# A change to a kernel

A Trainium2 kernel in Tile. Each change is traced through the code before it is run; then its result is given, and at the end why.

## The inputs

From the reference program:

~~~python
D_MODEL = 1024
BATCH = 1
SEQ = 1024
DEPTH = 1
GRID_W = 64
CTX_LEN = 256
FF_HALF = 2816
F_GROUPS = 4
F_GROUP_DIM = 128
F_WIDTH = F_GROUPS * F_GROUP_DIM
M_HEADS = 4
M_HEAD_DIM = 256
M_WIDTH = M_HEADS * M_HEAD_DIM
CONV_K = 3
CHUNK = 128
N_ADA = 9
EPS = 1e-6
COL_F = 0
COL_Q = COL_F + F_WIDTH
COL_K = COL_Q + M_WIDTH
COL_V = COL_K + M_WIDTH
COL_O = COL_V + M_WIDTH
COL_GATES = COL_O + M_WIDTH
COL_BR = COL_GATES + 4 * M_HEADS
IN_WIDTH = COL_BR + 2 * D_MODEL
kernel_name = "hybrid_fourier_mlstm_dit_layer"
_drawn_inputs = setup_inputs
def setup_inputs(seed: int = 0) -> dict:
    key = jax.random.key(seed)
    ks = jax.random.split(key, 20)
    nrm = lambda k, shape, s: jax.random.normal(k, shape, jnp.float32) * s
    D = D_MODEL
    b_in = nrm(ks[10], (DEPTH, IN_WIDTH), 0.02)
    f_bias = jnp.linspace(3.0, 6.0, M_HEADS, dtype=jnp.float32)
    b_in = b_in.at[:, COL_GATES + M_HEADS:COL_GATES + 2 * M_HEADS].add(f_bias)
    b_in = b_in.at[:, COL_GATES + 3 * M_HEADS:COL_GATES + 4 * M_HEADS].add(f_bias)
    return {
        "x": nrm(ks[0], (BATCH, SEQ, D), 1.0),
        "c": nrm(ks[1], (BATCH, D), 1.0),
        "ctx": nrm(ks[2], (BATCH, CTX_LEN, D), 1.0),
        "c_ctx": nrm(ks[3], (D,), 1.0),
        "w_ada": nrm(ks[4], (DEPTH, D, N_ADA * D), D ** -0.5),
        "b_ada": nrm(ks[5], (DEPTH, N_ADA * D), 0.02),
        "norm_g": 1.0 + nrm(ks[6], (DEPTH, 6, D), 0.05),
        "w13_a": nrm(ks[7], (DEPTH, D, 2 * FF_HALF), D ** -0.5),
        "w2_a": nrm(ks[8], (DEPTH, FF_HALF, D), FF_HALF ** -0.5),
        "w_in": nrm(ks[9], (DEPTH, D, IN_WIDTH), D ** -0.5),
        "b_in": b_in,
        "conv_w": nrm(ks[11], (DEPTH, CONV_K, 2 * M_WIDTH), CONV_K ** -0.5),
        "conv_b": nrm(ks[12], (DEPTH, 2 * M_WIDTH), 0.02),
        "head_g": 1.0 + nrm(ks[13], (DEPTH, M_WIDTH), 0.05),
        "w_four": nrm(ks[14], (DEPTH, F_WIDTH, D), F_WIDTH ** -0.5),
        "w_mproj": nrm(ks[15], (DEPTH, M_WIDTH, D), M_WIDTH ** -0.5),
        "w_out": nrm(ks[16], (DEPTH, D, D), D ** -0.5),
        "w13_b": nrm(ks[17], (DEPTH, D, 2 * FF_HALF), D ** -0.5),
        "w2_b": nrm(ks[18], (DEPTH, FF_HALF, D), FF_HALF ** -0.5),
    }
def setup_inputs(seed=0):
    import zlib
    import numpy as np
    out = dict(_drawn_inputs(seed))
    spreads = {}
    factors = {'ctx': 3.633, 'conv_b': 8.0, 'head_g': 3.81}
    for name, (base, spread) in spreads.items():
        noise = np.random.default_rng([zlib.crc32(name.encode()), seed]).standard_normal(out[name].shape)
        drawn = base * np.exp(spread * noise) if base else spread * noise
        out[name] = __import__('jax').numpy.asarray(drawn.astype(out[name].dtype))
    for name, factor in factors.items():
        out[name] = (out[name] * factor).astype(out[name].dtype)
    return out
~~~

## The kernel

This version passes the check below. Parts that the changes do not touch are left out, as marked.

~~~python
import math
from collections import deque
from contextlib import ExitStack
import numpy as np
import concourse.bass as bass
import concourse.tile as tile
from concourse import mybir
F32 = mybir.dt.float32
F32R = mybir.dt.float32r
AF = mybir.ActivationFunctionType
ALU = mybir.AluOpType
P = 128
D = 1024
ND = D // P
SEQ = 1024
CTX = 256
TB = 512
NB = SEQ // TB
FF = 2816
NF = FF // P
HEADS = 4
DH = 256
# ... lines 23 to 28 left out
class Kernel:
    def __init__(self, tc, es, a, out):
        self.tc, self.nc, self.a, self.out = tc, tc.nc, a, out
        pool = lambda name, **kw: es.enter_context(tc.tile_pool(name=name, bufs=1, **kw))
        self.sb = pool("sb")
        self.ps = pool("ps", space=bass.MemoryType.PSUM)
        self.dr = pool("dr", space=bass.MemoryType.DRAM)
        self.n = 0
        self.bg = deque()
        self.ahead = deque()
# ... lines 39 to 44 stand in the diff
        while self.deferred:
            self.deferred.popleft()[1]()
    def tick(self, part):
        for d in self.deferred:
# ... lines 49 to 54 stand in the diff
                next(self.bg[0])
                self.credit -= 1.0
            except StopIteration:
                self.bg.popleft()
    def drain(self):
        self.flush()
        while self.bg:
            for _ in self.bg.popleft():
                pass
            self.flush()
    def later(self, *gens, rate=1.0):
        self.bg.extend(gens)
        self.rate = rate
    def name(self, s):
        self.n += 1
        return f"{s}_{self.n}"
    def const(self, shape, name, dt=F32):
        return self.sb.tile(shape, dt, tag=name, name=name)
    SLOTS = {"u": 16, "g": 36, "st": 4, "m": 4, "o": 8, "t": 3, "b": 2, "rb": 2, "acc": 1, "ld": 2, "wa": 2}
    def slot(self, tag, dt=F32, shape=None):
        t = self.sb.tile([P, SLOT], dt, tag=tag, bufs=self.SLOTS[tag], name=self.name(tag))
        return t if shape is None else t[:, :shape]
    def s512(self, tag, dt=F32):
        return self.slot(tag, dt)[:, :TB]
    def mm(self):
# ... lines 80 to 87 stand in the diff
        return self.sb.tile(shape, dt, tag=name, bufs=bufs, name=self.name(name))
    def wload(self, srcs):
        raw = self.sb.tile([P, 1024], F32, tag="wr", bufs=3, name=self.name("wr"))
        a = srcs[0].shape[1]
        o = 0
        for x in srcs:
            b = x.shape[2]
            self.nc.sync.dma_start(raw[:, : a * sum(y.shape[2] for y in srcs)].rearrange(
                "p (a b) -> p a b", a=a)[:, :, o : o + b], x)
            o += b
        return raw
    def wunit(self, src):
        nc = self.nc
        srcs = src if isinstance(src, list) else [src]
        a = srcs[0].shape[1]
        bs = [x.shape[2] for x in srcs]
        raw = self.ahead.popleft() if self.ahead else self.wload(srcs)
        hi = self.sb.tile([P, 1024], F32R, tag="wh", bufs=3, name=self.name("wh"))
        lo = self.sb.tile([P, 1024], F32R, tag="wl", bufs=3, name=self.name("wl"))
        rv, hv, lv = (t[:, : a * sum(bs)].rearrange("p (a b) -> p a b", a=a) for t in (raw, hi, lo))
        nc.scalar.copy(hv, rv)
        nc.vector.tensor_tensor(lv, rv, hv.bitcast(F32), op=ALU.subtract)
        return hv, lv
    def split_act(self, hi, lo, src):
        self.nc.scalar.copy(hi, src)
        self.nc.vector.tensor_tensor(lo, src, hi.bitcast(F32), op=ALU.subtract)
    def mm3(self, out, st, mv, first, last):
        sh, sl = st
        mh, ml = mv
        mul = self.nc.tensor.matmul
        mul(out, sh, mh, start=first, stop=False)
        mul(out, sh, ml, start=False, stop=False)
        mul(out, sl, mh, start=False, stop=last)
    def setup(self):
# ... lines 122 to 134 left out
        def rows(parts, n, name, eng):
            t = self.s512("ld")
            r0 = 0
            for src in parts:
                src = src.rearrange("(r c) -> r c", c=P)
# ... lines 140 to 144 left out
            col = self.const([P, n], name)
# ... lines 146 to 150 left out
        self.sc = self.const([P, ND, 2], "sc")
        nc.scalar.activation(self.sc[:, :, 0], ca[:, 0:8], AF.Silu)
        nc.scalar.activation(self.sc[:, :, 1], ca[:, 8:16], AF.Silu)
        self.rows = rows
# ... lines 155 to 157 left out
    def setup_rest(self):
        nc, a = self.nc, self.a
        flat = lambda x: x.rearrange("a b -> (a b)")
        rows = self.rows
# ... lines 162 to 180 left out
    def ada_first(self):
        nc = self.nc
        w = self.a["w_ada"][0]
        for hf in range(2):
            for ch in (1, 0):
                c0 = ch * D + hf * TB
                pt = self.mm()
                for k in range(ND):
                    t = self.s512("g")
                    nc.sync.dma_start(t, w[k * P : (k + 1) * P, c0 : c0 + TB])
                    nc.tensor.matmul(pt[:2, :], self.sc[:, k, :], t, start=k == 0, stop=k == ND - 1)
                row = self.s512("t")
                nc.scalar.copy(row[:2, :], pt[:2, :])
                self.ada_cols(row, (0, 1), ch, hf)
            if hf == 0:
                w13 = self.a["w13_a"][0].rearrange("(k p) c -> p k c", p=P)
# ... lines 197 to 210 stand in the diff
                        if k == 0:
                            nc.vector.tensor_scalar_mul(acc[s], t, self.sc[:, k, s : s + 1])
                        else:
                            nc.vector.scalar_tensor_tensor(acc[s], t, self.sc[:, k, s : s + 1], acc[s],
                                                           op0=ALU.mult, op1=ALU.add)
# ... lines 216 to 227 stand in the diff
        nc = self.nc
        pc = self.aux()
        for d in range(4):
            nc.tensor.transpose(pc[:, 2 * d : 2 * d + 2], row[:2, d * P : (d + 1) * P], self.ident[:2, :2])
        j = slice(ch * 8 + hf * 4, ch * 8 + hf * 4 + 4)
        pv = pc[:, :8].rearrange("p (d s) -> p d s", s=2)
        for s in streams:
            nc.vector.tensor_tensor(self.ada[s][:, j], pv[:, :, s], self.b_ada[:, j], op=ALU.add)
    def pre(self, s, i, halves=(0, 1)):
        nc = self.nc
        key = ("pre", s, i)
        if key not in self.sgl:
            self.sgl[key] = self.const([P, ND], f"pre{s}{i}")
        t = self.sgl[key]
        ada, g = self.ada[s], self.norm_g
        o, n = 4 * halves[0], 4 * len(halves)
        nc.vector.scalar_tensor_tensor(
            t[:, o : o + n], ada[:, (3 * i + 1) * 8 + o : (3 * i + 1) * 8 + o + n], 1.0,
            g[:, 2 * i * 8 + o : 2 * i * 8 + o + n], op0=ALU.add, op1=ALU.mult)
        return t, ada[:, 3 * i * 8 : 3 * i * 8 + 8]
# ... lines 248 to 261 left out
    def rows_bcast(self, rstd, n):
        pt = self.aux()
        for j in range(n):
            self.nc.tensor.matmul(pt[:, j * P : (j + 1) * P], rstd[:, j : j + 1].to_broadcast([P, P]), self.ident,
                                  start=True, stop=True)
        return pt[:, : n * P]
    def sumsq(self, tiles, T, out, name=None):
        nc = self.nc
        acc = self.slot("acc")[:, :T]
        for d in range(ND):
            if d == 0:
                nc.scalar.activation(acc, tiles[d], AF.Square)
            else:
                sq = self.slot("b")[:, :T]
                nc.scalar.activation(sq, tiles[d], AF.Square)
                nc.vector.tensor_tensor(acc, acc, sq, op=ALU.add)
            yield
        n = T // P
        pt = self.aux()
        for j in range(n):
# ... lines 282 to 288 stand in the diff
        ssq = self.small([P, 16], "x_ssq")
        tiles = [self.slot("o")[:, :T] for _ in range(ND)] if keep else []
        for j0 in range(0, n, 2):
# ... lines 292 to 301 stand in the diff
            for d0 in range(0, ND, 2):
                pt = self.aux("qc" if d0 % 4 else "aux")
                for i in range(2):
                    for j in range(2):
                        o = i * 256 + j * P
                        c = ((d0 + i) % 4) * P
                        nc.tensor.transpose(pt[:, o : o + P], xs[j, d0 // 4][:, c : c + P], self.ident)
                pv = pt.rearrange("p (i t) -> p i t", i=2)
                tok = slice(j0 * P, (j0 + 2) * P)
                if keep:
# ... lines 312 to 318 stand in the diff
                yield
        tot = self.small([P, 16], "x_tot")
        sv = ssq[:, : 2 * n].rearrange("p (j h) -> p j h", h=2)
        nc.vector.tensor_tensor(tot[:, :n], sv[:, :, 0], sv[:, :, 1], op=ALU.add)
        out += [xT, self.rstd_of(tot[:, :n], n, D, f"rx_{name}"), tiles]
    def spill(self, scr, tiles):
        for d, t in enumerate(tiles):
            self.nc.sync.dma_start(scr[d * P : (d + 1) * P, :], t)
            yield
    def prenorm(self, tiles, rstd, T, s, i, u, stages=None):
        nc = self.nc
        hi, lo = u
        pt = self.rows_bcast(rstd[0], T // P)
        rb = self.slot("rb")[:, :T]
        nc.scalar.copy(rb, pt)
        if stages is None:
            sc, sh = self.pre(s, i)
        for d in range(ND):
            if stages is not None and d % 4 == 0:
                hf = next(stages)
                sc, sh = self.pre(s, i, (hf,))
# ... lines 340 to 343 left out
            nc.scalar.activation(hi[d], t, AF.Identity, bias=sh[:, d : d + 1])
            nc.vector.scalar_tensor_tensor(lo[d], t, sh[:, d : d + 1], hi[d].bitcast(F32),
                                           op0=ALU.add, op1=ALU.subtract)
    def reload(self, scr, T, c0=0):
        def f(d):
            t = self.slot("ld")[:, :T]
            self.nc.gpsimd.dma_start(t, scr[d * P : (d + 1) * P, c0 : c0 + T])
            return t
        return f
    def new_u(self, tag="u"):
# ... lines 354 to 380 stand in the diff
        for dp in range(ND // 2):
            pd = [self.mm(), self.mm()]
            for k0 in range(0, nk, 4):
                wh, wl = self.wunit(w[:, k0 : min(k0 + 4, nk), dp * 256 : (dp + 1) * 256])
# ... lines 385 to 393 stand in the diff
                res.append(o)
        return res
    def gain(self, s, i):
        if ("post", s, i) not in self.sgl:
            self.sgl["post", s, i] = self.post(s, i)
        return self.sgl["post", s, i]
    def residual(self, o, T, s, i, base, scr=None, c0=0, r=None, name=None):
# ... lines 401 to 405 left out
        sg = self.gain(s, i)
        pt = self.rows_bcast(q[0], T // P)
        rb = self.slot("rb")[:, :T]
# ... lines 409 to 418 left out
    def ffn_ctx_in(self, w13, uh, ul):
# ... lines 420 to 422 left out
        for c in range(6):
# ... lines 424 to 428 left out
            for k0 in range(0, ND, 2):
                cols = [h * FF + c * 512 for h in range(2)]
# ... lines 431 to 435 left out
                for h, src in enumerate(units):
                    ww = self.wunit(src)
# ... lines 438 to 445 left out
            for tt in range(2):
                pa = halves[0][tt][:, :wid]
                pb = halves[1][tt][:, :wid] if c < 5 else halves[0][tt][:, 256:512]
                sil = self.s512("t")
# ... lines 450 to 454 left out
    def ctx_turn(self, gt, n, g):
        nc = self.nc
        for f2 in range(n):
# ... lines 458 to 464 left out
            gh, gl = self.s512(tag, F32R), self.s512(tag, F32R)
# ... lines 466 to 468 left out
    def ffn_ctx_out(self, w2, g):
        nc = self.nc
        w = w2.rearrange("(k p) c -> p k c", p=P)
        pd = [[self.mm(), self.mm()], [self.mm(), self.mm()]]
        for k in range(NF):
            wh, wl = self.wunit(w[:, k : k + 1, :])
# ... lines 475 to 483 left out
        for tt in range(2):
            for h in range(2):
                o = self.s512("o")
                nc.vector.tensor_copy(o, pd[tt][h])
                junk = self.s512("b")
# ... lines 489 to 496 left out
        rstd = self.rstd_of(tot[:, :2], 2, D)
        for tt in range(2):
# ... lines 499 to 502 left out
        sg = self.gain(1, 0)
# ... lines 504 to 536 left out
        for tt in range(ntt):
            sinks(tt, ps[tt])
    def bias_row(self, col, tag="rb"):
# ... lines 540 to 544 left out
        def sink(tt, pt):
            c = base + tt
            for i in range(2):
                t = v[i][c // 2][:, (c % 2) * 257 : (c % 2) * 257 + 257]
                nc.vector.tensor_tensor(t[:, :256], pt[:, i * 256 : (i + 1) * 256], brow[:, i * 256 : (i + 1) * 256],
                                        op=ALU.add)
                nc.gpsimd.memset(t[:, 256:257], 1.0)
# ... lines 552 to 554 left out
        raw = self.sb.tile([P, 1024], F32, tag="wr", bufs=3, name=self.name("wr"))
        hi = self.sb.tile([P, 1024], F32R, tag="wh", bufs=3, name=self.name("wh"))
        lo = self.sb.tile([P, 1024], F32R, tag="wl", bufs=3, name=self.name("wl"))
        src = self.s512("b")[:, :P].rearrange("p (k c) -> p k c", k=ND)
# ... lines 559 to 567 left out
    def gate_rows(self, psums, T, m0, full, nm):
        nc = self.nc
        R = 36
        n = T // P
        NC = n * len(psums)
        sm = lambda k: self.const([R, k], self.name("gr"))
        dirs = ((slice(0, 4), 1), (slice(32, 36), -1))
        bl, cml, mm, mi, ml, dec = (self.small([R, 9], f"gr{i}", bufs=1) for i in range(6))
# ... lines 576 to 636 left out
        cols = self.const([P, nq, NC, 8], f"cols_{nm}")
# ... lines 638 to 676 left out
    def ctx_project(self, u):
        nc = self.nc
        uh, ul = u
# ... lines 680 to 684 left out
        gates = self.gate_rows([pg], CTX, None, False, "c")
# ... lines 686 to 710 left out
            def sink(tt, pt, raw=raw):
                raw[tt] = self.s512("u")
                nc.scalar.copy(raw[tt], pt)
# ... lines 714 to 722 left out
        self.drain()
    def ctx_states(self, heads, kt, va, gates):
        nc = self.nc
        cols, rs, db, mo = gates
# ... lines 727 to 730 left out
        C = None
        for n, (h, d, c) in enumerate(todo):
# ... lines 733 to 738 left out
            C = N
# ... lines 740 to 744 left out
        ww = self.wunit(w[:, :, col : col + P])
# ... lines 746 to 753 left out
        def sink(ps):
            for b in range(NB):
                t = self.s512("b")
                nc.scalar.activation(t, ps[b], AF.Tanh, bias=self.hp[:, pc : pc + 1], scale=0.5)
                nc.gpsimd.dma_start(scr[r * P : (r + 1) * P, b * TB : (b + 1) * TB], t)
# ... lines 759 to 762 left out
        def sink(ps):
            xs = [self.slot("wa") for _ in range(NB)]
            bias = self.prm[:, 72 + ct : 73 + ct]
            ev = lambda o, i: nc.scalar.activation(o, i, AF.Identity, bias=bias)
            nc.gpsimd.memset(xs[0][:, 0:1], 0.0)
            nc.gpsimd.memset(xs[1][:, TB + 1 : TB + 2], 0.0)
            ev(xs[0][:, 1 : TB + 1], ps[0])
            ev(xs[1][:, 1 : TB + 1], ps[1])
            nc.vector.tensor_copy(xs[1][:, 0:1], xs[0][:, TB : TB + 1])
            nc.vector.tensor_copy(xs[0][:, TB + 1 : TB + 2], xs[1][:, 1:2])
            for b in range(NB):
                self.conv(xs[b], TB, ct, outs[b])
        self.feat_major(C_Q + ct * P, u2, sink)
        return outs
    def mlstm_head(self, h, q, k, v, gates):
        nc = self.nc
        cols, rs, db, _ = gates
        at = lambda t, i, c: t[i][c // 4][:, (c % 4) * P : (c % 4 + 1) * P]
        col = lambda qn, c, d: cols[:, qn, c, d * 4 + h : d * 4 + h + 1]
        col2 = lambda qn, c: cols[:, qn, c, :].rearrange("p (d h) -> p d h", d=2)[:, :, h]
        st = []
# ... lines 784 to 813 left out
        def weights(c):
            A, B = self.s512("m"), self.s512("m")
# ... lines 816 to 841 left out
            dn, rd, sc = den[:, 4:6], den[:, 6:8], den[:, 8:10]
# ... lines 843 to 858 left out
        def values(c):
# ... lines 860 to 865 left out
            rstd = self.rstd_of(den[:, 10:11], 1, DH)
# ... lines 867 to 895 left out
    def fourier_cols(self, u2):
# ... lines 897 to 901 left out
        for b in range(NB):
            def sink(tt, pt):
                z = self.s512("g")
                nc.vector.tensor_tensor(z, pt, br, op=ALU.add)
                self.defer(lambda z=z, r0=b * TB + tt * P: turn(z, r0), 0.5 + 0.5 * tt)
# ... lines 907 to 915 left out
    def fourier_rest(self):
# ... lines 917 to 920 left out
        self.yf = self.scratch([4, P, 8, P], "yf")
        for j in range(8):
# ... lines 923 to 928 left out
            for g2 in range(2):
# ... lines 930 to 936 left out
                for i in range(2):
                    dst = Y[i].rearrange("p (g t) -> p g t", g=4)[:, 2 * g2 : 2 * g2 + 2, :]
                    (nc.scalar.copy if i else nc.vector.tensor_copy)(dst, pv[:, :, i, :])
            pt = self.mm()
            for i in range(2):
                nc.tensor.matmul(pt, kh[:, i * P : (i + 1) * P], Y[i], start=i == 0, stop=i == 1)
# ... lines 943 to 971 stand in the diff
        for d in range(ND):
            if d % 2 == 0:
                uf = self.wunit(wf[:, :, d * P : (d + 2) * P])
            pf, pm = self.mm(), self.mm()
            c = slice((d % 2) * P, (d % 2 + 1) * P)
            self.tick(2 / 3)
            for k in range(4):
                self.mm3(pf, (uf[0][:, k, c], uf[1][:, k, c]), yf[k], k == 0, k == 3)
            um = self.wunit(wm[:, :, d * P : (d + 1) * P])
# ... lines 981 to 987 stand in the diff
            nc.vector.scalar_tensor_tensor(tf, tf, 1.0, pf, op0=ALU.add, op1=ALU.mult)
            nc.vector.scalar_tensor_tensor(tm, tm, 1.0, pm, op0=ALU.add, op1=ALU.mult)
            nc.vector.tensor_tensor(tf, tf, tm, op=ALU.add)
            tag = "g" if d < 6 else "st"
            h, l = self.s512(tag, F32R), self.s512(tag, F32R)
# ... lines 993 to 999 stand in the diff
            for hf in range(2):
                pt = self.aux()
                for i in range(4):
                    nc.tensor.transpose(pt[:, i * P : (i + 1) * P], hs[hf * 4 + i][:, j * P : (j + 1) * P], self.ident)
                o = self.s512("t")
                (nc.scalar.copy if hf else nc.vector.tensor_copy)(o, pt)
                r = b * TB + j * P
                nc.gpsimd.dma_start(self.out[0, r : r + P, hf * TB : (hf + 1) * TB], o)
                yield
# ... lines 1009 to 1021 stand in the diff
    def final(self, w2, g, h2t, b):
        nc = self.nc
# ... lines 1024 to 1047 stand in the diff
                        c = slice(h * TB, (h + 1) * TB)
                        self.mm3(pd[tt][h], (g[k][0][:, s], g[k][1][:, s]), (wh[:, 0, c], wl[:, 0, c]),
                                 k == 0, k == NF - 1)
            for tt in range(2):
                ssq = self.small([P, 16], "x_ssq")
# ... lines 1053 to 1064 stand in the diff
        nc, a = self.nc, self.a
        w13, w2 = a["w13_a"][0], a["w2_a"][0]
        x = a["x"][0]
        block = lambda t, b: t[b * TB : (b + 1) * TB, :]
        ctx_u = lambda us: ([t[:, :CTX] for t in us], [t[:, CTX : 2 * CTX] for t in us])
        xl, xc = [[], []], []
        self.setup()
        for _ in self.load_x(block(x, 0), TB, "0", xl[0], keep=True):
            pass
        u = self.new_u()
# ... lines 1075 to 1106 stand in the diff
        self.later(self.ctx_residual(os, ssq, self.reload(xc[0], CTX), self.h1c, rc1), rate=2.0)
        gw = self.gate_weights()
        pg = [self.mm() for _ in range(NB)]
        for b in range(NB):
            for k in range(ND):
                self.mm3(pg[b][:100, :], (gw[0][:, k, :], gw[1][:, k, :]), (u2[b][0][k], u2[b][1][k]),
                         k == 0, k == ND - 1)
            t = self.s512("m")
            nc.scalar.copy(t[:100, :], pg[b][:100, :])
            pg[b] = t
        uc = ctx_u([self.slot("u", F32R) for _ in range(ND)])
        self.later(self.prenorm(self.reload(self.h1c, CTX), rc1, CTX, 1, 1, uc), rate=2.0)
        self.fourier_cols(u2)
        self.drain()
# ... lines 1121 to 1131 stand in the diff
                for b in range(NB):
                    self.tok_major(C_V + h * DH,
                                   lambda k, tt: (u2[b][0][k][:, tt * P : (tt + 1) * P],
                                                  u2[b][1][k][:, tt * P : (tt + 1) * P]),
                                   4, self.v_sink(v, NCH, b * 4, br))
            k = [self.qk_proj(8 + 2 * h + i, u2) for i in range(2)]
            q = [None, None]
            self.later(self.mlstm_head(h, q, k, v[h % 2], gates), rate=5.0)
            for i in range(2):
                q[i] = self.qk_proj(2 * h + i, u2)
            self.rate = 5.0
            if h == 0:
                self.fourier_rest()
# ... lines 1145 to 1175 stand in the diff
    def cs(n):
        i = np.arange(n)
        ph = 2.0 * np.pi * ((i[:, None] * i[None, :]) % n) / n
        return np.cos(ph), np.sin(ph)
# ... lines 1180 to 1212 left out
~~~

## The check

Each version is built for the chip and then run in the instruction-level simulator with its race detector on. The run must end, and the outputs must be finite and agree with the reference within bounds. A version can fail by a data race, a semaphore race, a deadlock, NaN or inf, wrong values, a read of memory that it has not written, or a refusal by the build. The simulator fills memory that was never written with NaN and refuses most reads of bytes that still belong to an earlier tile. Tile gives a tile its slot at its first write; tiles of one tag take their slots in the order in which the code first writes them, while other ready work may be reordered; a deadlock over slots is found when the kernel is built. The race detector takes semaphore waits and drains, with what follows from them, as order. Queue order serves between TensorE's matmuls and transposes, except in the row-tile case below; on another engine it does not order a compute instruction's write after an earlier compute instruction's read, whatever the distance. It also counts as data races, when nothing orders them, two engines on one PSUM bank and 32-partition quadrant, reads included; two matmuls from different row tiles of one tiling mode into one bank and quadrant; and two Pool instructions in which different Q7 cores both read or both write the same 16 partitions, the cores being counted from each operand's start partition. A wait on an engine's compute instruction covers its earlier compute instructions. Most reads of SBUF or PSUM bytes last written under another tensor's name are refused, padding included.

## Change 1, to the kernel above

~~~diff
--- before.py
+++ after.py
@@ -39,6 +39,7 @@
         self.deferred = deque()
         self.rate = 1.0
         self.credit = 0.0
+        self.side, self.side_rate, self.side_credit = None, 0.0, 0.0
     def defer(self, fn, parts=1.0):
         self.deferred.append([parts, fn])
     def flush(self):
@@ -49,6 +50,11 @@
             d[0] -= part
         while self.deferred and self.deferred[0][0] <= 0:
             self.deferred.popleft()[1]()
+        if self.side is not None:
+            self.side_credit += self.side_rate * part
+            while self.side_credit >= 1.0:
+                self.side_credit -= 1.0
+                next(self.side, None)
         self.credit = min(self.credit + self.rate * part, 8.0)
         while self.bg and self.credit >= 1.0:
             try:
@@ -80,8 +86,9 @@
         return self.ps.tile([P, TB], F32, tag="mm", bufs=4, name=self.name("mm"))
     def aux(self, tag="aux"):
         return self.ps.tile([P, TB], F32, tag=tag, bufs=2, name=self.name(tag))
-    def gslot(self, f):
-        return self.s512("g" if f < 18 else "st" if f < 20 else "m", F32R)
+    def gslot(self, f, b):
+        early = ("b", "ld", "wa", "rb") if b == 0 else ("st", "st", "m", "m")
+        return self.s512(early[f] if f < 4 else "g", F32R)
     def scratch(self, shape, name):
         return self.dr.tile(shape, F32, tag=name, name=name)
     def small(self, shape, name, bufs=2, dt=F32):
@@ -197,14 +204,14 @@
                 for col in (0, FF, P):
                     self.ahead.append(self.wload([w13[:, :, col : col + P]]))
             yield hf
-    def ada_rest(self, streams, chunks):
+    def ada_rest(self, streams, chunks, tags=("wa", "u", "u", "b")):
         nc = self.nc
         w = self.a["w_ada"][0]
         for ch in chunks:
             for hf in range(2):
-                acc = {s: self.s512("o") for s in streams}
+                acc = {s: self.s512(tags[1]) for s in streams}
                 for k in range(ND):
-                    t = self.s512("wa")
+                    t = self.s512(tags[0])
                     nc.sync.dma_start(t, w[k * P : (k + 1) * P, ch * D + hf * TB : ch * D + (hf + 1) * TB])
                     yield
                     for s in streams:
@@ -216,12 +223,12 @@
                 yield
                 pr = self.aux()
                 for s in streams:
-                    ah, al = self.s512("o", F32R), self.s512("o", F32R)
+                    ah, al = self.s512(tags[2], F32R), self.s512(tags[2], F32R)
                     self.split_act(ah, al, acc[s])
                     for i, part in enumerate((ah, al)):
                         nc.tensor.matmul(pr[:2, :], self.sel[:, s, :], part, start=s == streams[0] and i == 0,
                                          stop=s == streams[-1] and i == 1)
-                row = self.s512("b")
+                row = self.s512(tags[3])
                 nc.scalar.copy(row[:2, :], pr[:2, :])
                 self.ada_cols(row, streams, ch, hf)
     def ada_cols(self, row, streams, ch, hf):
@@ -282,7 +289,7 @@
             nc.tensor.matmul(pt[:, j : j + 1], acc[:, j * P : (j + 1) * P], self.ones, start=True, stop=True)
         out.append(self.rstd_of(pt[:, :n], n, D, name))
         yield
-    def load_x(self, src, T, name, out, keep=False):
+    def load_x(self, src, T, name, out, keep=False, tag="o"):
         nc = self.nc
         n = T // P
         xT = self.scratch([D, T], f"xT_{name}")
@@ -292,10 +299,10 @@
             xs = {}
             for j in range(2):
                 for hf in range(2):
-                    x = xs[j, hf] = self.s512("g" if keep else "o")
+                    x = xs[j, hf] = self.s512("g" if keep else tag)
                     r = (j0 + j) * P
                     nc.sync.dma_start(x, src[r : r + P, hf * TB : (hf + 1) * TB])
-                    junk = self.s512("b")
+                    junk = self.s512("b" if tag == "o" else tag)
                     q = 2 * (j0 + j) + hf
                     nc.scalar.activation(junk, x, AF.Square, accum_out=ssq[:, q : q + 1])
                 yield
@@ -312,7 +319,7 @@
                     for i in range(2):
                         nc.scalar.copy(tiles[d0 + i][:, tok], pv[:, i, :])
                 else:
-                    o = self.s512("o")
+                    o = self.s512(tag)
                     nc.scalar.copy(o, pt)
                     nc.gpsimd.dma_start(xT[d0 * P : (d0 + 2) * P, tok].rearrange("(i p) t -> p i t", p=P),
                                         o.rearrange("p (i t) -> p i t", i=2))
@@ -354,27 +361,203 @@
         hs = [self.s512(tag, F32R) for _ in range(ND)]
         ls = [self.s512(tag, F32R) for _ in range(ND)]
         return hs, ls
-    def ffn_in(self, w13, uh, ul):
+    NP = NF // 2
+    def operands(self, tiles, rstd, u, s, i, out):
+        nc = self.nc
+        uh, ul = u
+        pt = self.rows_bcast(rstd[0], TB // P)
+        rb = self.s512("rb")
+        nc.scalar.copy(rb, pt)
+        sc, sh = self.pre(s, i)
+        out[1], out[2] = (uh[:4], ul[:4]), (uh[4:], ul[4:])
+        for n in (6, 5, 7, 4, 3):
+            out[n] = ([], [])
+        for k in range(4):
+            pair = {6: "g", 5: "g", 7: "g", 4: "g", 3: "g" if k < 2 else "st"}
+            new = {}
+            for n in (6, 5, 7, 4, 3):
+                new[n] = hi, lo = self.s512(pair[n], F32R), self.s512(pair[n], F32R)
+                out[n][0].append(hi)
+                out[n][1].append(lo)
+            x1, x2 = tiles(k), tiles(k + 4)
+            u1, u2, s1 = self.s512("b"), self.s512("wa"), self.s512("b")
+            yield
+            nc.gpsimd.tensor_tensor(u1, uh[k].bitcast(F32), ul[k].bitcast(F32), op=ALU.add)
+            nc.gpsimd.tensor_tensor(u2, uh[k + 4].bitcast(F32), ul[k + 4].bitcast(F32), op=ALU.add)
+            a, b = sh[:, k : k + 1], sh[:, k + 4 : k + 5]
+            nc.vector.scalar_tensor_tensor(x1, x1, sc[:, k : k + 1], rb, op0=ALU.mult, op1=ALU.mult)
+            nc.scalar.activation(x1, x1, AF.Identity, bias=a)
+            nc.vector.scalar_tensor_tensor(x2, x2, sc[:, k + 4 : k + 5], rb, op0=ALU.mult, op1=ALU.mult)
+            yield
+            nc.vector.scalar_tensor_tensor(s1, x2, b, x1, op0=ALU.add, op1=ALU.add)
+            hi, lo = new[4]
+            nc.scalar.activation(hi, x2, AF.Identity, bias=b)
+            nc.vector.scalar_tensor_tensor(lo, x2, b, hi.bitcast(F32), op0=ALU.add, op1=ALU.subtract)
+            nc.vector.tensor_tensor(x1, u1, x1, op=ALU.subtract)
+            yield
+            nc.vector.tensor_tensor(u1, s1, u1, op=ALU.subtract)
+            nc.vector.tensor_tensor(u2, u2, u1, op=ALU.subtract)
+            for n, t in ((6, u1), (5, s1), (7, x1), (3, u2)):
+                self.split_act(*new[n], t)
+                yield
+    def glu(self, p, g, gate, gs, j, b):
+        f = p + j * self.NP
+        self.nc.vector.tensor_tensor(gate, g, gate, op=ALU.mult)
+        self.nc.gpsimd.dma_start(gs[f * P : (f + 1) * P, b * TB : (b + 1) * TB], gate)
+    def pair_weights(self, w, q, n0, W, p1s):
+        nc = self.nc
+        p, h = q // 2, q % 2
+        col = h * FF + p * P
+        cols = (col, col + self.NP * P)
+        if q % 2 == 0:
+            raw = [self.wload([w[:, :, c : c + P]]) for c in cols]
+            b11, b21, b12, b22 = (raw[i][:, o : o + TB] for i in range(2) for o in (0, TB))
+        else:
+            raw = [[self.s512(tag) for _ in range(2)] for tag in ("b", "ld")]
+            for c, r in zip(cols, raw):
+                for t, k in zip(r, (0, 4)):
+                    nc.sync.dma_start(t.rearrange("p (k c) -> p k c", c=P), w[:, k : k + 4, c : c + P])
+            (b11, b21), (b12, b22) = raw
+        if p < n0:
+            W["p1"] = self.s512("rb")
+            nc.sync.dma_start(W["p1"], p1s[q])
+        yield "raw"
+        unit = lambda tag: self.sb.tile([P, 1024], F32R, tag=tag, bufs=3, name=self.name(tag))
+        new = lambda: (self.s512("o", F32R), self.s512("o", F32R))
+        if p >= n0:
+            hi, lo = unit("wh"), unit("wl")
+            for n, b in ((1, b11), (2, b21)):
+                c = slice((n - 1) * TB, n * TB)
+                W[n] = hi[:, c], lo[:, c]
+                if q % 2:
+                    self.split_act(*W[n], b)
+            if q % 2 == 0:
+                self.split_act(hi, lo, raw[0])
+        t3, t2 = self.s512("wa"), self.s512("wa")
+        nc.vector.tensor_tensor(t3, b22, b12, op=ALU.subtract)
+        nc.vector.tensor_tensor(t2, t3, b11, op=ALU.add)
+        yield 1
+        W[6] = new()
+        self.split_act(*W[6], t2)
+        yield 6
+        W[7] = new()
+        self.split_act(*W[7], t3)
+        yield 7
+        W[4] = hi, lo = new()
+        t4 = lo.bitcast(F32)
+        nc.vector.tensor_tensor(t4, b21, t2, op=ALU.subtract)
+        self.split_act(hi, lo, t4)
+        yield 4
+        W[5] = hi, lo = new()
+        t1 = lo.bitcast(F32)
+        nc.vector.tensor_tensor(t1, b12, b11, op=ALU.subtract)
+        self.split_act(hi, lo, t1)
+        yield 5
+        W[3] = unit("wh")[:, :TB], unit("wl")[:, :TB]
+        self.split_act(*W[3], b22)
+        yield 3
+    def pair_products(self, q, n0, W, U, gs, gates):
+        nc = self.nc
+        p, h = q // 2, q % 2
+        def product(n):
+            wh, wl = W[n]
+            acc = self.mm()
+            for k in range(4):
+                self.tick(1 / 8)
+                c = slice(k * P, (k + 1) * P)
+                self.mm3(acc, (wh[:, c], wl[:, c]), (U[n][0][k], U[n][1][k]), k == 0, k == 3)
+            return acc
+        def sink(t, j, b):
+            if h == 0:
+                gates[j, b] = self.s512("m")
+                nc.scalar.activation(gates[j, b], t, AF.Silu)
+            else:
+                self.glu(p, t, gates.pop((j, b)), gs, j, b)
+        add = lambda o, x, y: nc.vector.tensor_tensor(o, x, y, op=ALU.add)
+        if p >= n0:
+            p1 = self.s512("t")
+            nc.scalar.copy(p1, product(1))
+            yield 1
+        else:
+            p1 = W["p1"]
+        u2 = self.s512("t")
+        add(u2, product(6), p1)
+        yield 6
+        if p >= n0:
+            add(p1, product(2), p1)
+            sink(p1, 0, 0)
+            yield 2
+        u3 = self.s512("t")
+        add(u3, product(7), u2)
+        yield 7
+        t = self.s512("t")
+        add(t, product(4), u3)
+        sink(t, 0, 1)
+        yield 4
+        p5 = product(5)
+        add(u3, p5, u3)
+        add(u2, p5, u2)
+        sink(u3, 1, 1)
+        yield 5
+        add(u2, product(3), u2)
+        sink(u2, 1, 0)
+        yield 3
+    def ffn_in(self, w13, n0, first, U, gs):
         nc = self.nc
         w = w13.rearrange("(k p) c -> p k c", p=P)
-        g = []
-        for f in range(NF):
-            ab = []
-            for col in (f * P, FF + f * P):
-                ww = self.wunit(w[:, :, col : col + P])
-                pt = self.mm()
-                for k in range(ND):
-                    self.tick(1 / 8)
-                    self.mm3(pt, (ww[0][:, k, :], ww[1][:, k, :]), (uh[k], ul[k]), k == 0, k == ND - 1)
-                ab.append(pt)
-            sil = self.s512("t")
-            nc.scalar.activation(sil, ab[0], AF.Silu)
-            nc.vector.tensor_tensor(sil, ab[1], sil, op=ALU.mult)
-            gh, gl = self.gslot(f), self.gslot(f)
-            self.split_act(gh, gl, sil)
-            g.append((gh, gl))
-        return g
-    def proj_out(self, w2, g):
+        p1s = self.scratch([2 * n0, P, TB], self.name("p1s"))
+        N = 2 * self.NP
+        W, gates = [{} for _ in range(N)], {}
+        prep = [self.pair_weights(w, q, n0, W[q], p1s) for q in range(N)]
+        prod = [self.pair_products(q, n0, W[q], U, gs, gates) for q in range(N)]
+        upto = lambda q, stage: q < N and next(x for x in prep[q] if x == stage)
+        for p in range(n0):
+            if p == n0 - 1:
+                self.drain()
+            ws = [self.wunit(w[:, :, c : c + P]) for c in (p * P, FF + p * P)]
+            if p == n0 - 1:
+                upto(0, "raw")
+                upto(0, 3)
+                upto(1, "raw")
+            p1 = []
+            for o in (0, 4):
+                for h in range(2):
+                    pt = self.mm()
+                    for k in range(o, o + 4):
+                        self.tick(1 / 8)
+                        self.mm3(pt, (ws[h][0][:, k, :], ws[h][1][:, k, :]), (first[0][k], first[1][k]),
+                                 k == o, k == o + 3)
+                    if o == 0:
+                        t = self.s512("t")
+                        nc.scalar.copy(t, pt)
+                        nc.gpsimd.dma_start(p1s[2 * p + h], t)
+                        p1.append(t)
+                    elif h == 0:
+                        gate = self.s512("m")
+                        nc.vector.tensor_tensor(gate, pt, p1[0], op=ALU.add)
+                        nc.scalar.activation(gate, gate, AF.Silu)
+                    else:
+                        nc.vector.tensor_tensor(pt, pt, p1[1], op=ALU.add)
+                        self.glu(p, pt, gate, gs, 0, 0)
+        for q in range(N):
+            upto(q + 2, "raw")
+            upto(q + 1, 1)
+            if q == N - 1:
+                yield
+            for n in prod[q]:
+                if n not in (1, 2):
+                    upto(q + 1, n)
+                if q == N - 1 and n in (6, 7, 4):
+                    yield
+    def g_loader(self, gs, b):
+        def f(k):
+            hi, lo = self.gslot(k, b), self.gslot(k, b)
+            raw = lo.bitcast(F32)
+            self.nc.gpsimd.dma_start(raw, gs[k * P : (k + 1) * P, b * TB : (b + 1) * TB])
+            self.split_act(hi, lo, raw)
+            return hi, lo
+        return f
+    def proj_out(self, w2, g, load=None, then=None, g2=None):
         w = w2.rearrange("(k p) c -> p k c", p=P)
         nk = w.shape[1]
         res = []
@@ -385,9 +568,16 @@
                 for kk in range(wh.shape[1]):
                     k = k0 + kk
                     self.tick(1 / 4)
+                    if load is not None and len(g) < nk:
+                        g.append(load(len(g)))
                     for j in range(2):
                         c = slice(j * P, (j + 1) * P)
                         self.mm3(pd[j], (wh[:, kk, c], wl[:, kk, c]), g[k], k == 0, k == nk - 1)
+                    if then is not None and dp == ND // 2 - 1:
+                        if k == 0:
+                            g2 += [then(i) for i in range(4)]
+                        if k >= 4:
+                            g2.append(then(k))
             for j in range(2):
                 o = self.s512("o")
                 self.nc.scalar.copy(o, pd[j])
@@ -943,29 +1133,34 @@
             o = self.s512("b")
             nc.scalar.copy(o, pt)
             nc.gpsimd.dma_start(self.yf[:, :, j, :].rearrange("g p t -> p g t"), o.rearrange("p (g t) -> p g t", g=4))
-    def merge(self, b):
-        nc, a = self.nc, self.a
-        yf, hm = [], []
+    def merge_in(self, b, tags, out):
+        nc = self.nc
+        yf, hm = out
         c0 = b * TB
         for g in range(4):
             t = self.s512("ld")
             src = self.yf[g].rearrange("p j (r c) -> p j r c", c=8)[:, :, b * 8 : (b + 1) * 8, :]
             nc.gpsimd.dma_start(t.rearrange("p (j r c) -> p j r c", j=8, r=8), src)
             tv = t.rearrange("p (j r c) -> p r j c", j=8, r=8)
-            h, l = self.s512("g", F32R), self.s512("g", F32R)
+            h, l = self.s512(tags[g], F32R), self.s512(tags[g], F32R)
             v = lambda x: x.rearrange("p (r j c) -> p r j c", r=8, j=8)
             nc.scalar.copy(v(h), tv)
             nc.vector.tensor_tensor(v(l), tv, v(h).bitcast(F32), op=ALU.subtract)
             yf.append((h, l))
+            yield
         for d in range(ND):
             rows = slice(d * P, (d + 1) * P)
             t, o = self.s512("ld"), self.s512("wa")
             nc.gpsimd.dma_start(t, self.hn[rows, c0 : c0 + TB])
             nc.gpsimd.dma_start(o, self.th_o[rows, c0 : c0 + TB])
             nc.vector.scalar_tensor_tensor(t, o, 1.0, t, op0=ALU.add, op1=ALU.mult)
-            h, l = self.s512("g", F32R), self.s512("g", F32R)
+            h, l = self.s512(tags[4 + d], F32R), self.s512(tags[4 + d], F32R)
             self.split_act(h, l, t)
             hm.append((h, l))
+            yield
+    def merge(self, b, yf, hm):
+        nc, a = self.nc, self.a
+        c0 = b * TB
         y = []
         wf = a["w_four"][0].rearrange("(k p) c -> p k c", p=P)
         wm = a["w_mproj"][0].rearrange("(k p) c -> p k c", p=P)
@@ -981,7 +1176,7 @@
             for k in range(ND):
                 self.tick(1 / 10)
                 self.mm3(pm, (um[0][:, k, :], um[1][:, k, :]), hm[k], k == 0, k == ND - 1)
-            tf, tm = self.s512("wa"), self.s512("wa")
+            tf, tm = self.s512("t"), self.s512("wa")
             rows = slice(d * P, (d + 1) * P)
             nc.gpsimd.dma_start(tf, self.th_f[rows, c0 : c0 + TB])
             nc.gpsimd.dma_start(tm, self.th_m[rows, c0 : c0 + TB])
@@ -993,7 +1188,7 @@
             nc.scalar.activation(h, tf, AF.Copy, scale=0.5)
             nc.vector.scalar_tensor_tensor(l, tf, 0.5, h.bitcast(F32), op0=ALU.mult, op1=ALU.subtract)
             y.append((h, l))
-        return self.proj_out(a["w_out"][0], y)
+        return y
     def store_out(self, hs, b):
         nc = self.nc
         for j in range(TB // P):
@@ -1009,13 +1204,13 @@
     def to_tokens(self, scr, b, dst):
         nc = self.nc
         for d in range(ND):
-            t = self.s512("ld")
+            t = self.s512("u")
             nc.gpsimd.dma_start(t, scr[d * P : (d + 1) * P, b * TB : (b + 1) * TB])
             yield
             pt = self.aux("qc")
             for j in range(4):
                 nc.tensor.transpose(pt[:, j * P : (j + 1) * P], t[:, j * P : (j + 1) * P], self.ident)
-            o = self.s512("b")
+            o = self.s512("u")
             nc.scalar.copy(o, pt)
             nc.gpsimd.dma_start(dst[:, d * P : (d + 1) * P].rearrange("(j p) c -> p j c", p=P),
                                 o.rearrange("p (j c) -> p j c", j=4))
@@ -1024,24 +1219,27 @@
         w = w2.rearrange("(k p) c -> p k c", p=P)
         sg = self.gain(0, 2)
         rows = []
-        for h in range(2):
-            pt = self.rows_bcast(sg[:, 4 * h : 4 * h + 4], 4)
-            rows.append(self.s512("rb"))
-            nc.scalar.copy(rows[h], pt)
         for pair in range(2):
             if pair == 0:
                 pd = [[self.mm(), self.mm()], [self.mm(), self.mm()]]
             else:
                 pd = [[self.aux(), self.aux()], [self.aux("qc"), self.aux("qc")]]
             base = []
-            for tt in range(2):
-                r = (2 * pair + tt) * P
-                for h in range(2):
-                    t = self.s512("o")
-                    nc.sync.dma_start(t, h2t[r : r + P, h * TB : (h + 1) * TB])
-                    base.append(t)
             for k in range(NF):
                 wh, wl = self.wunit(w[:, k : k + 1, :])
+                self.tick(1)
+                if k == 17:
+                    self.drain()
+                    for tt in range(2):
+                        r = (2 * pair + tt) * P
+                        for h in range(2):
+                            t = self.s512("o")
+                            nc.sync.dma_start(t, h2t[r : r + P, h * TB : (h + 1) * TB])
+                            base.append(t)
+                    for h in range(2 if pair == 0 else 0):
+                        pt = self.rows_bcast(sg[:, 4 * h : 4 * h + 4], 4)
+                        rows.append(self.s512("rb"))
+                        nc.scalar.copy(rows[h], pt)
                 for tt in range(2):
                     s = slice((2 * pair + tt) * P, (2 * pair + tt + 1) * P)
                     for h in range(2):
@@ -1053,12 +1251,15 @@
                 for h in range(2):
                     junk = self.s512("b")
                     nc.scalar.activation(junk, pd[tt][h], AF.Square, accum_out=ssq[:, h : h + 1])
+                ts = []
+                for h in range(2):
+                    t = self.s512("t" if tt else "m")
+                    nc.vector.tensor_tensor(t, pd[tt][h], rows[h], op=ALU.mult)
+                    ts.append(t)
                 nc.vector.tensor_tensor(ssq[:, 2:3], ssq[:, 0:1], ssq[:, 1:2], op=ALU.add)
                 rstd = self.rstd_of(ssq[:, 2:3], 1, D)
-                for h in range(2):
-                    t = self.s512("t")
-                    nc.vector.scalar_tensor_tensor(t, pd[tt][h], rstd, rows[h], op0=ALU.mult, op1=ALU.mult)
-                    (nc.gpsimd if h else nc.vector).tensor_tensor(t, t, base[2 * tt + h], op=ALU.add)
+                for h, t in enumerate(ts):
+                    nc.vector.scalar_tensor_tensor(t, t, rstd, base[2 * tt + h], op0=ALU.mult, op1=ALU.add)
                     r = b * TB + (2 * pair + tt) * P
                     nc.sync.dma_start(self.out[0, r : r + P, h * TB : (h + 1) * TB], t)
     def run(self):
@@ -1075,32 +1276,39 @@
         for _ in self.prenorm(lambda d: xl[0][2][d], xl[0][1:], TB, 0, 0, u, self.ada_first()):
             pass
         self.setup_rest()
-        self.later(self.spill(xl[0][0], xl[0][2]), self.load_x(block(x, 1), TB, "1", xl[1]), self.ada_rest([0, 1], [2]),
-                   self.load_x(a["ctx"][0], CTX, "c", xc), rate=1.5)
+        U = {}
+        def second():
+            yield from self.operands(self.reload(xl[1][0], TB), xl[1][1:], u, 0, 0, U)
+        self.later(self.spill(xl[0][0], xl[0][2]), self.load_x(block(x, 1), TB, "1", xl[1]),
+                   second(), rate=5.0)
         self.credit = -10.0
         self.h1c = self.scratch([D, CTX], "h1c")
         self.h1 = self.scratch([D, SEQ], "h1")
+        gs = self.scratch([FF, SEQ], "gs")
         rc1, r1 = [], [[], []]
+        g = [[], []]
+        load = [self.g_loader(gs, b) for b in range(NB)]
+        for _ in self.ffn_in(w13, 9, u, U, gs):
+            g[0] += [load[0](k) for k in range(4)]
+        self.later(self.load_x(a["ctx"][0], CTX, "c", xc, tag="u"), self.ada_rest([0, 1], [2, 3], "uuuu"),
+                   rate=2.2)
         for b in range(NB):
-            g = self.ffn_in(w13, *u)
-            self.drain()
             if b == 0:
-                u = self.new_u()
-                self.later(self.prenorm(self.reload(xl[1][0], TB), xl[1][1:], TB, 0, 0, u), rate=0.5)
+                o = self.proj_out(w2, g[0], load[0], load[1], g[1])
             else:
-                uc = ctx_u([self.slot("u", F32R) for _ in range(ND)])
-                self.later(self.prenorm(self.reload(xc[0], CTX), xc[1:], CTX, 1, 0, uc), rate=0.5)
-            o = self.proj_out(w2, g)
+                o = self.proj_out(w2, g[1])
             self.drain()
             self.later(self.residual(o, TB, 0, 0, self.reload(xl[b][0], TB), self.h1, b * TB, r1[b], f"r1_{b}"),
-                       rate=2.0)
+                       rate=1.5)
             if b == 0:
-                self.later(self.ada_rest([0, 1], [3, 4]), self.ada_rest([0], [5, 6, 7, 8]), rate=3.0)
+                uc = ctx_u([self.slot("u", F32R) for _ in range(ND)])
+                self.later(self.prenorm(self.reload(xc[0], CTX), xc[1:], CTX, 1, 0, uc),
+                           self.ada_rest([0, 1], [4]), rate=3.0)
         u2 = []
         def enter(b):
             u2.append(self.new_u("g"))
             yield from self.prenorm(self.reload(self.h1, TB, b * TB), r1[b], TB, 0, 1, u2[b])
-        self.later(enter(0), enter(1), rate=1.0)
+        self.later(enter(0), enter(1), rate=1.3)
         g = self.ffn_ctx_in(w13, *uc)
         os, ssq = self.ffn_ctx_out(w2, g)
         self.drain()
@@ -1121,11 +1329,15 @@
         self.ctx_project(uc)
         gates = self.gate_rows(pg, TB, self.m0, True, "l")
         self.hn = self.scratch([D, SEQ], "hn")
+        xm = [([], []), ([], [])]
         self.th_o, self.th_f, self.th_m = (self.scratch([D, SEQ], f"th_{i}") for i in "ofm")
         fill = [(col, pc, scr, r) for col, pc, scr in ((C_O, 88, self.th_o), (C_BR, 96, self.th_f),
                                                        (C_BR + D, 104, self.th_m)) for r in range(ND)]
         v = None
+        self.side_rate = 3.0
         for h in range(HEADS):
+            if h == 1:
+                self.side = self.ada_rest([0], [5, 6, 7, 8], ("ld", "acc", "rb", "b"))
             if h % 2 == 0:
                 v = [[self.slot("u") for _ in range(4)] for _ in range(2)]
                 br = self.bias_row(C_V + h * DH)
@@ -1145,31 +1357,39 @@
             for col, pc, scr, r in fill[h * 6 : h * 6 + 6]:
                 self.gate_proj(col + r * P, pc + r, scr, r, u2)
             self.drain()
+            if h == HEADS - 1:
+                for _ in self.merge_in(0, "u" * 8 + "g" * 4, xm[0]):
+                    pass
+        for _ in self.side:
+            pass
+        self.side = None
         self.h2 = self.scratch([D, SEQ], "h2")
         r2 = [[], []]
-        nxt = None
+        U, g, gs = {}, [[], []], self.scratch([FF, SEQ], "gs2")
+        load = [self.g_loader(gs, b) for b in range(NB)]
         for b in range(NB):
-            o = self.merge(b)
+            y = self.merge(b, *xm[b])
+            self.drain()
+            if b == 0:
+                self.later(self.merge_in(1, "g" * 12, xm[1]), rate=2.0)
+            o = self.proj_out(a["w_out"][0], y)
             self.drain()
             self.later(self.residual(o, TB, 0, 1, self.reload(self.h1, TB, b * TB), self.h2, b * TB, r2[b], f"r2_{b}"),
                        rate=2.0)
             if b == 0:
-                nxt = self.new_u()
-                self.later(self.prenorm(self.reload(self.h2, TB), r2[0], TB, 0, 2, nxt), rate=2.0)
+                u = self.new_u()
+                self.later(self.prenorm(self.reload(self.h2, TB), r2[0], TB, 0, 2, u), rate=2.0)
+            else:
+                self.later(self.operands(self.reload(self.h2, TB, TB), r2[1], u, 0, 2, U), rate=5.0)
         w13, w2 = a["w13_b"][0], a["w2_b"][0]
-        for b in range(NB):
-            g = self.ffn_in(w13, *nxt)
-            self.drain()
-            if b == 1:
-                self.final(w2, g, h2t, b)
-                break
-            nxt = self.new_u()
-            self.later(self.prenorm(self.reload(self.h2, TB, TB), r2[1], TB, 0, 2, nxt), rate=0.5)
-            o = self.proj_out(w2, g)
-            self.drain()
-            h2t = self.scratch([TB, D], "h2t")
-            self.later(self.residual(o, TB, 0, 2, self.reload(self.h2, TB)), self.store_out(o, b),
-                       self.to_tokens(self.h2, 1, h2t), rate=1.0)
+        for _ in self.ffn_in(w13, 9, u, U, gs):
+            g[0] += [load[0](k) for k in range(4)]
+        h2t = self.scratch([TB, D], "h2t")
+        self.later(self.to_tokens(self.h2, 1, h2t), rate=1.0)
+        o = self.proj_out(w2, g[0], load[0], load[1], g[1])
+        self.drain()
+        self.later(self.residual(o, TB, 0, 2, self.reload(self.h2, TB)), self.store_out(o, 0), rate=3.0)
+        self.final(w2, g[1], h2t, 1)
 _INS = ["x", "c", "ctx", "c_ctx", "w_ada", "b_ada", "norm_g", "w13_a", "w2_a", "w_in", "b_in", "conv_w", "conv_b",
         "head_g", "w_four", "w_mproj", "w_out", "w13_b", "w2_b"]
 def constants():
~~~

### Trace

1. Hunks in diff order.
   - `side` generator state is added, and `tick` advances it.
   - `gslot(f, b)` uses tags b/ld/wa/rb (2 slots each) for f<4 of block 0, st/m for block 1, and `g` (36 slots) otherwise.
   - `ada_rest` and `load_x` take tags. `operands` fills U from `g` and `st`.
   - `glu`, `pair_weights`, `pair_products` and a new generator `ffn_in` split the product into seven half-size ones. They use tags o, t, m, rb, wh, wl and wr, and DRAM `p1s` and `gs`.
   - `g_loader` reads `gs` into `gslot` tiles, and `proj_out` gains `load`, `then`, `g2`.
   - `merge` is split into `merge_in` and `merge`. `to_tokens` moves to tag u. `final` loads base and rows at k == 17.
   - `run` drives `ffn_in` as a generator for both FFNs.

2. Does `operands` fit in its slots? For k = 0..3, the names 6, 5, 7 and 4 each take two `g`, which is 4·4·2 = 32. Name 3 takes `g` for k<2 (4 more) and `st` for k = 2, 3 (4). The totals are 36 `g` and 4 `st`, equal to the constants. `out[1]` and `out[2]` are the halves of `u` (16 slots), already written by `prenorm`. This closes by count.

3. Can `upto` run off the end of a `prep` generator? It is `next(x for x in prep[q] if x == stage)`, and stages come as "raw",1,6,7,4,5,3.
   - Before the main loop, prep[0] runs to 3 and prep[1] to "raw".
   - At q=0: `upto(2, "raw")`, `upto(1, 1)`, then prod[0] (p=0<9) yields 6,7,4,5,3, and prep[1] follows in that order.
   - At q=18 (p=9) prod yields 1,6,2,7,4,5,3. Values 1 and 2 are skipped, so prep[19] sees 6,7,4,5,3.
   - At q=21, `q < N` is false for 22 and 23.
   No StopIteration arises.

4. Are the Winograd sums right? With p1+product(6) as u2 and u2+product(7) as u3, the code forms p1+P2 for (0,0), u3+P4 for (0,1), u3+P5 for (1,1), and u2+P5+P3 for (1,0). Here t2 = b22−b12+b11, t3 = b22−b12, t4 = b21−t2, t1 = b12−b11. On the moving side, s1 = x2'+x1', and the first update of u1 gives s1 minus the old u1. These follow the seven-product scheme in form, and nothing stands out as a sign fault.

5. Tag `o` in `pair_weights`: `new()` gives two each for 6, 7, 4, 5, so 8 per q against 8 slots. For q+1, W[6] is prepared after product(6) of q is issued, and it takes the two slots that product frees. W[7], W[4] and W[5] go the same way. Tag `t`: p1, u2, u3 and then t make four for p≥9, but p1's last use is `sink(p1, 0, 0)`, before t, so three slots serve.

6. DRAM `p1s`: `W["p1"]` for q is read from `p1s[q]`. Index 2p+h is written at trip p of the first loop, whose last trip p=8 writes 16 and 17. The read of 0 at p=8 follows the write of 0 at p=0, and 17 is read far later. Tile tracks these dependences, so the read bytes are written.

7. How often does `ffn_in` yield to its caller? Only at q == N−1 = 21: once by
   `if q == N - 1: yield`
   before the products, and then by
   `if q == N - 1 and n in (6, 7, 4): yield`.
   For q=21, p=10≥9, so prod yields 1,6,2,7,4,5,3, and the test is met for 6, 7 and 4. That makes four yields.

8. What does the caller do at each?
   `for _ in self.ffn_in(w13, 9, u, U, gs):`
   `    g[0] += [load[0](k) for k in range(4)]`
   The comprehension restarts at k=0 every time. After yield one, g[0] has four pairs (f = 0..3); after yield four it has sixteen: f = 0,1,2,3 four times over.

9. Which slots do these take? `gslot(0,0)` gives two `b` tiles (hi and lo), `gslot(1,0)` two `ld`, `gslot(2,0)` two `wa`, `gslot(3,0)` two `rb`. Each of those tags has 2 slots, so the first yield fills all four tags. The second yield's `load[0](0)` creates two more `b` tiles, first written by its DMA into `raw`. They need the slots of the first pair.

10. When does the first pair release? Its readers are in `proj_out`: `self.mm3(pd[j], ..., g[k], ...)` with k=0 for every dp = 0..3. `wh` and `wl` are weights only. So the first `b` pair is held until dp=3, k=0 has read it.

11. Can dp=3, k=0 be reached without the second pair? Entry g[4] is the second yield's `load[0](0)`, and `len(g)` is 16 already, so `proj_out` uses g[4] as it stands. In dp=0 at k=4 the matmul into `pd[j]` reads g[4]. Without it dp=0's accumulation does not finish, its two `mm` tiles are not evacuated by `self.nc.scalar.copy(o, pd[j])`, and of the 4 `mm` slots dp=0 holds two, with dp=1's two tiles next in order, which need g[4] as well. So dp=2 and dp=3 cannot write. Could reordering of ready work escape? No: dp=3 needs `mm` slots, which need g[4], which needs the `b` slots, which need dp=3. The cycle holds on any order.

12. Does anything let the old tiles go early? g[0][0..3] remain the list entries that k=0..3 index, so their readers are real accesses. `len(g) < nk` then appends f = 16..21, so entries 4..15 would also carry the wrong f rows if it ran. The second FFN, with `gs2`, has the same loop and the same four yields.

13. Other places, briefly. `glu` with a PSUM `pt` as one input stores only the SBUF `gate` by DMA, which is legal: the Trainium skill says DMA cannot reach PSUM, and here it does not. In `final`, `base` is filled at k == 17 and first read after the k loop. `tf` moved to `t`, with three slots and a short life.

14. Weighing: the seven-product bookkeeping closes. The loader loop asks tags of two slots for eight tiles each, all held to the end of `proj_out`, and steps 10 and 11 give a cycle independent of schedule. It should be met when the build allocates slots, before any value is compared. The wrong f rows in entries 4..15 would come only after that. The forecast is a deadlock over slots.

Verdict before the run: it deadlocks (chance of passing: 2 in 100).

### Result

The version deadlocked.

~~~text
DeadlockException: Deadlock detected!
Tile gr0_2061_9135 (needed by I-9141, InstMemset from kernel.py::767) is waiting for a slot of tag 'gr0' of pool 'sb' (bufs=1); all of that tag's slots are held by gr0_1875_8442.
Tile gr1_2062_9136 (needed by I-9142, InstMemset from kernel.py::767) is waiting for a slot of tag 'gr1' of pool 'sb' (bufs=1); all of that tag's slots are held by gr1_1876_8443.
Tile gr2_2063_9137 (needed by I-9143, InstMemset from kernel.py::767) is waiting for a slot of tag 'gr2' of pool 'sb' (bufs=1); all of that tag's slots are held by gr2_1877_8444.
Tile gr3_2064_9138 (needed by I-9144, InstMemset from kernel.py::767) is waiting for a slot of tag 'gr3' of pool 'sb' (bufs=1); all of that tag's slots are held by gr3_1878_8445.
Tile gr4_2065_9139 (needed by I-9145, InstMemset from kernel.py::767) is waiting for a slot of tag 'gr4' of pool 'sb' (bufs=1); all of that tag's slots are held by gr4_1879_8446.
Tile rb_914_3969 (needed by I-3970, InstDMACopy from kernel.py::556) is waiting for a slot of tag 'rb' of pool 'sb' (bufs=2); all of that tag's slots are held by rb_901_3918, rb_902_3919.
Tile wa_912_3964 (needed by I-3965, InstDMACopy from kernel.py::556) is waiting for a slot of tag 'wa' of pool 'sb' (bufs=2); all of that tag's slots are held by wa_899_3913, wa_900_3914.
Tile b_908_3954 (needed by I-3955, InstDMACopy from kernel.py::556) is waiting for a slot of tag 'b' of pool 'sb' (bufs=2); all of that tag's slots are held by b_895_3903, b_896_3904.
Tile ld_910_3959 (needed by I-3960, InstDMACopy from kernel.py::556) is waiting for a slot of tag 'ld' of pool 'sb' (bufs=2); all of that tag's slots are held by ld_897_3908, ld_898_3909.
Tile wh_1004_4364 (needed by I-4366, InstTensorCopy from kernel.py::115) is waiting for a slot of tag 'wh' of pool 'sb' (bufs=3); all of that tag's slots are held by wh_976_4216, wh_985_4264, wh_991_4306.
[cut]
~~~

## Trying a fix

Steps 9 to 11 found it. Waiting b_908, ld_910, wa_912 and rb_914 are the second yield's `lo` tiles for f = 0..3; their holders, b_895 to rb_902, are the first yield's pairs. Each yield must load one f; the `gs2` loop needs the same.

~~~diff
--- before.py
+++ after.py
@@ -1289,6 +1289,6 @@
         g = [[], []]
         load = [self.g_loader(gs, b) for b in range(NB)]
-        for _ in self.ffn_in(w13, 9, u, U, gs):
-            g[0] += [load[0](k) for k in range(4)]
+        for k, _ in enumerate(self.ffn_in(w13, 9, u, U, gs)):
+            g[0].append(load[0](k))
         self.later(self.load_x(a["ctx"][0], CTX, "c", xc, tag="u"), self.ada_rest([0, 1], [2, 3], "uuuu"),
                    rate=2.2)
@@ -1383,6 +1383,6 @@
                 self.later(self.operands(self.reload(self.h2, TB, TB), r2[1], u, 0, 2, U), rate=5.0)
         w13, w2 = a["w13_b"][0], a["w2_b"][0]
-        for _ in self.ffn_in(w13, 9, u, U, gs):
-            g[0] += [load[0](k) for k in range(4)]
+        for k, _ in enumerate(self.ffn_in(w13, 9, u, U, gs)):
+            g[0].append(load[0](k))
         h2t = self.scratch([TB, D], "h2t")
         self.later(self.to_tokens(self.h2, 1, h2t), rate=1.0)
~~~

Four yields now load f = 0, 1, 2, 3 once, filling the two slots each of `b`, `ld`, `wa` and `rb`; `proj_out` appends f = 4..21 in 36 `g` slots. By the first yield all `pair_weights` work is issued. The main risk is a fault that the deadlock hid, such as `side` sharing `rb` with `bias_row`, or the `m` tiles in `final`, which wait for pair 1's matmuls on other banks. The printed counts close, so a pass is likelier. Chance of passing: 76 in 100.

The patched version was refused by the build.

~~~text
DOES NOT COMPILE: [INTERNAL_ERROR] [NCC_INLA001] Unhandled exception with message: === BIR verification failed ===
Reason: Instruction output is consumed by FP32r matmult I-1464 but is not rounded to FP32r
Instruction: I-1326
Opcode: TensorTensor
Instruction Source: (TensorTensor: I-1326)Source Kernel "kernel:"File "kernel.py",line 448
Output index: 0
Argument AP:
Access Pattern: [[514,128],[1,512]]
Offset: 0
Memory Location: {o_330_1325}@SB<0,32928>(128x2056)#Internal DebugInfo: <o_330_1325||[128, 514]>
[cut]
~~~

### A second try, on top of the first

The slot deadlock is gone; a second fault, which it hid, now shows at compile time. TensorTensor I-1326, kernel.py line 448, writes tile o_330_1325, which FP32r matmult I-1464 reads, and its output is not rounded to FP32r. Counting back from the `g_loader` DMA at line 556, line 448 is the `t4` subtract: `t4 = lo.bitcast(F32)` puts an unrounded F32 sum into W[4]'s `lo`, though `split_act` then overwrites it. `t1` repeats this, and `g_loader` has a DMA write such a view; the cut message shows neither. A repair needs F32 scratch outside matmul operands. `t2` and `t3` are dead after stages 4's subtract and 7, so they serve without new slots; `g_loader` can use `t`, since all `b`, `ld`, `wa` and `rb` slots are held.

~~~diff
--- before.py
+++ after.py
@@ -444,13 +444,11 @@
         self.split_act(*W[7], t3)
         yield 7
-        W[4] = hi, lo = new()
-        t4 = lo.bitcast(F32)
-        nc.vector.tensor_tensor(t4, b21, t2, op=ALU.subtract)
-        self.split_act(hi, lo, t4)
+        W[4] = new()
+        nc.vector.tensor_tensor(t2, b21, t2, op=ALU.subtract)
+        self.split_act(*W[4], t2)
         yield 4
-        W[5] = hi, lo = new()
-        t1 = lo.bitcast(F32)
-        nc.vector.tensor_tensor(t1, b12, b11, op=ALU.subtract)
-        self.split_act(hi, lo, t1)
+        W[5] = new()
+        nc.vector.tensor_tensor(t3, b12, b11, op=ALU.subtract)
+        self.split_act(*W[5], t3)
         yield 5
         W[3] = unit("wh")[:, :TB], unit("wl")[:, :TB]
@@ -553,5 +551,5 @@
         def f(k):
             hi, lo = self.gslot(k, b), self.gslot(k, b)
-            raw = lo.bitcast(F32)
+            raw = self.s512("t")
             self.nc.gpsimd.dma_start(raw, gs[k * P : (k + 1) * P, b * TB : (b + 1) * TB])
             self.split_act(hi, lo, raw)
~~~

No printed line then writes an F32 view of a matmul operand. The `wa` tiles live until stage 5, still two per q, and the next pair's come later. At the yields `t` holds at most `u2`, `u3` and one raw tile, three in all; the background of `proj_out` there takes no `t`. Slot allocation already closed once with the first patch. Left are races, value errors or a further build refusal, none of which has been tested yet. Chance of passing: 77 in 100.

The patched version passed the check.

The run confirms both tries' cures together; the patched version was not run on a chip. The `t1` and `g_loader` hunks were not tested alone. What goes is the use of `lo` as scratch. "Each yield must load one f" is too strong: the index need only advance, with free slots for what each yield loads. In "`t` holds at most `u2`, `u3` and one raw tile", the yield after 6 holds `p1`, `u2` and raw, still three. That the background of `proj_out` takes no `t` rests in part on `rstd_of`, which `load_x` calls and whose lines are left out.

## Why change 1 failed

A slot comes free only after its tile's last use, here its last reader, so a loader with fixed early tags must not, with no free slots, ask for a block again where the last readers of the first tiles wait for the new ones; the code gives that rule and the deadlock confirms it. Before the change `ffn_in` made each f once, and its 44 tiles just filled 36 `g`, 4 `st` and 4 `m` slots.

The second rule comes from the build's refusal: as the message puts it, for a TensorTensor, an output that an FP32r matmul consumes must be rounded to FP32r. The refused instruction wrote an F32 sum into a tile that is later a matmul operand. In code order `split_act` replaced the sum before any matmul read it, yet the build objected to the earlier write. Before the change `wunit` kept the F32 values in `raw`, apart from `hi` and `lo`, and wrote those two as F32R, so no printed operand tile served as F32 scratch. The patch restores that separation with the dead `wa` tiles and with `t`.

On a chip. The build stops while the instructions are being ordered, so no program exists and nothing reaches a chip.

The trace in hindsight. The forecast was right, by the right cause. Steps 7 to 11 decided it, and they hold.

Step 5's claim for `t` also holds: for odd q the sink calls `glu`, which only reads p1, and for p<9 `p1` is `W["p1"]` on `rb`, so three `t` tiles arise there. In step 9 the DMA writes only the `lo` tile of the pair; `hi` gets its first write from `split_act`. Step 1's list of tags is incomplete: `pair_weights` also takes `b`, `ld` and `wa`.

What the trace passed over is the dtype of scratch. Step 4 checks t4 and t1 as sums and step 9 notes the DMA into `raw`, but neither asks whether an F32 view of an operand's `lo` would be accepted. The deadlock hid that refusal until the first try. The wrong rows of step 12 were never run; the patched version loads each f once.

To carry over. When a loader with fixed early tags is called from a generator's loop, count the yields and check that its index advances between them, then compare the tiles asked of each tag with its slots and their last reader. Check also that TensorTensor writes into a tile read by an FP32r matmul are rounded, scratch writes included.
